# A change to a kernel

A Trainium2 kernel in raw Bass. Each change is traced through the code before it is run; then its result is given, and at the end why.

## The inputs

From the reference program:

~~~python
D_MODEL = 1024
BATCH = 1
SEQ = 256
DEPTH = 1
DEC_BATCH = 8
DEC_SEQ = 8
PAST_LEN = 2048
PAGE_SIZE = 128
SSD_D_INNER = D_MODEL
SSD_HEADDIM = 64
SSD_HEADS = SSD_D_INNER // SSD_HEADDIM
SSD_GROUPS = 2
SSD_STATE = 128
SSD_CONV = 4
SSD_CHUNK = 128
SSD_CONV_DIM = SSD_D_INNER + 2 * SSD_GROUPS * SSD_STATE
S5_WIDTH = D_MODEL
S5_GROUP = 16
S5_GROUPS = S5_WIDTH // S5_GROUP
S5_STATE = 64
IN_PROJ_SPLITS = (
    SSD_D_INNER,
    SSD_D_INNER + SSD_CONV_DIM,
    SSD_D_INNER + SSD_CONV_DIM + SSD_HEADS,
    SSD_D_INNER + SSD_CONV_DIM + SSD_HEADS + S5_WIDTH,
    SSD_D_INNER + SSD_CONV_DIM + SSD_HEADS + S5_WIDTH + D_MODEL,
)
IN_PROJ_DIM = SSD_D_INNER + SSD_CONV_DIM + SSD_HEADS + S5_WIDTH + 2 * D_MODEL
MEM_LEN = 256
MEM_HEADS = 4
MEM_HEAD_DIM = D_MODEL // MEM_HEADS
MOE_GROUPS = 4
MOE_EXPERTS_PER_GROUP = 8
MOE_TOP_K = 2
MOE_D_FF = D_MODEL // 2
NORM_EPS = 1e-6
kernel_name = 'hybrid_ssd_s5_memxattn_hmoe_step'
~~~

The reference program's inputs, by name, type and shape:

~~~text
x_prompt: float32 [1, 256, 1024]
x_sample: float32 [8, 8, 1024]
state_conv: float32 [1, 8, 3, 1536]
state_ssd: float32 [1, 8, 16, 64, 128]
state_s5_re: float32 [1, 8, 64, 64]
state_s5_im: float32 [1, 8, 64, 64]
cache_mem_k: float32 [1, 8, 256, 4, 256]
cache_mem_v: float32 [1, 8, 256, 4, 256]
mem_prompt: float32 [1, 256, 1024]
norm_mix_g: float32 [1, 1024]
w_in: float32 [1, 1024, 5648]
conv_w: float32 [1, 4, 1536]
conv_b: float32 [1, 1536]
ssd_dt_bias: float32 [1, 16]
ssd_a_log: float32 [1, 16]
ssd_d: float32 [1, 16]
ssd_norm_g: float32 [1, 1024]
w_ssd_branch: float32 [1, 1024, 1024]
s5_lambda_re: float32 [1, 64, 64]
s5_lambda_im: float32 [1, 64, 64]
s5_log_step: float32 [1, 64]
s5_b_re: float32 [1, 64, 64, 16]
s5_b_im: float32 [1, 64, 64, 16]
s5_c_re: float32 [1, 64, 16, 64]
s5_c_im: float32 [1, 64, 16, 64]
s5_d: float32 [1, 1024]
w_glu: float32 [1, 1024, 2048]
b_glu: float32 [1, 2048]
w_mix_out: float32 [1, 1024, 1024]
norm_mem_q_g: float32 [1, 1024]
norm_mem_kv_g: float32 [1, 1024]
w_mem_q: float32 [1, 1024, 1024]
w_mem_k: float32 [1, 1024, 1024]
w_mem_v: float32 [1, 1024, 1024]
w_mem_o: float32 [1, 1024, 1024]
norm_ffn_g: float32 [1, 1024]
w_router_group: float32 [1, 1024, 4]
b_router_group: float32 [1, 4]
w_router_expert: float32 [1, 1024, 32]
b_router_expert: float32 [1, 32]
w_exp_gate: float32 [1, 4, 8, 1024, 512]
w_exp_up: float32 [1, 4, 8, 1024, 512]
w_exp_down: float32 [1, 4, 8, 512, 1024]
norm_final_g: float32 [1024]
~~~

## The kernel

This version passes the check below. Parts that the changes do not touch are left out, as marked.

~~~python
from contextlib import ExitStack
import concourse.bass as bass
from concourse import mybir
F32 = mybir.dt.float32
F32R = mybir.dt.float32r
I32 = mybir.dt.int32
ACT = mybir.ActivationFunctionType
ALU = mybir.AluOpType
AX = mybir.AxisListType
P = 128
D = 1024
KT = D // P
NP, NS = 256, 64
T = NP + NS
NB, LS = 8, 8
ROWS = (128, 128, 64)
NC = 3
# ... lines 18 to 23 left out
MEM, MH, MD = 256, 4, 256
# ... lines 25 to 49 left out
def places():
    place, before_it = list(HOME), [None] * AHEAD
    kept = [m for m in range(AHEAD) if HOME[m] not in LENT]
    for m in range(AHEAD, NCH):
        p = kept.pop(0)
        place.append(place[p])
        before_it.append(p)
        kept.append(m)
    return place, before_it
PLACE, HELD_BY = places()
def phase_extras(i):
# ... lines 61 to 66 left out
    else:
        x["U0"] = ["X0.1"]
        x["U3"].append("T0")
# ... lines 70 to 86 left out
BLOCKS = (
# ... lines 88 to 94 left out
    + [(f"sb{i}", "w_ssd_branch", BLK * i) for i in range(2)]
# ... lines 96 to 115 left out
def plan():
# ... lines 117 to 127 left out
    for ft in range(KT):
# ... lines 129 to 131 left out
        if ft == 0:
            j.append("kk1")
# ... lines 134 to 136 left out
    j.append("z2")
    j += [f"ecs{q}" for q in range(4)]
    for c in range(NC):
        j += [f"tr{c}0", f"tr{c}1", f"tb{c}", f"cb{c}"]
    j += [f"cs{hd}" for hd in range(4)]
    j += ["s00", "s01", "h00a", "h00b"]
    for t in range(KT):
        if t + 2 < KT:
            j += [f"cs{2 * t + 4}", f"cs{2 * t + 5}"]
        j.append(f"yi{t}")
        if t < KT - 1:
            j += [f"h0{t + 1}a", f"h0{t + 1}b"]
        j += [f"yw{t}", f"ns{t}a", f"ns{t}b", f"yx{t}"]
    j += ["s10", "s11", "hl0", "hl1"]
    j += [f"ga{m}" for m in range(4)] + ["ss4", "ga4", "ssy"]
    j += [f"ga{m}" for m in range(5, KT)] + [f"gb{m}" for m in range(4)]
    j += [f"sb{m}" for m in range(KT)] + [f"gb{m}" for m in range(4, KT)]
    for h in range(2):
        j += [f"gv{m}" for m in range(4 * h, 4 * h + 4)] + [f"gg{m}" for m in range(4 * h, 4 * h + 4)]
    for u in range(4):
# ... lines 157 to 177 stand in the diff
    return j
PLAN = plan()
RB = 6
BANK = {job: (n % RB, n // RB) for n, job in enumerate(PLAN)}
assert len(BANK) == len(PLAN)
LAST = {f"{kind}{i}": f"{kind}{4 * i + 3}" for kind, n in (("u5", 2), ("xbc", 3), ("mk", 2)) for i in range(n)}
LAST.update({f"mv{i}": f"mv{2 * i + 1}" for i in range(2)})
SEMS = (
    "ld_vec ld_par ld_x ld_mem ld_small ld_s5 ld_b ld_st0 ld_st1 ld_st2 ld_st3 ld_k0 ld_k1 ld_k2 ld_v0 ld_v1 ld_v2 ld_h ld_fin "
    "dve act pool consts rows ss var rs0 xn s5w s5c s5par bmat btab rtab rot hprev sls ctab kbd xc convout "
    "u5_out u5_in "
    "zs dtx sp_e dt_ready cs_in wdec etot bblk zf ze csm mt y_done ysq yr yn glu_used "
    "whi wlo hn_hi hn_lo yb_hi yb_lo u5_hi u5_lo mrg_hi mrg_lo q_hi q_lo ao_hi ao_lo diag rsb ssq rsn tn wrg nmax prn nmax_s pexp_s sb_full ob_full osb zeroed lgT rt_lg nm rt_a rt_e rt_m rt_d rt_x window npass "
    "raw_rest unit_done half_done hg rsf fys sil hid sel selw side4 side5 side6 side7 got4 got5 got6 got7 y_a y_b pass_done fy "
        "out_kv out_s5 out_st0 out_st1 out_st2 out_st3 out_hl ss_fin out_y out_y0"
).split()
def layer(nc, a, o):
    ctx = ExitStack()
    with ctx:
        def sb(name, shape, dt=F32):
            return ctx.enter_context(nc.sbuf_tensor(name, shape, dt))
# ... lines 199 to 201 left out
        ring = sb("ring", [P, RING * 4096])
        work_at = (nc.sbuf_base + 31) // 32 * 32
        work = sb("work", [P, 23820])
        def rounded(name, at, cols):
            return nc.alloc_sbuf_tensor_at(name, [P, cols], F32R, offset=at)
        usplit = rounded("usplit", ring_at + 4 * SPLIT_AT, 4 * CH)
        ops = {at: rounded(f"ops{at}", work_at + 4 * at, KT * T) for at in (0, 2560, 9216, 13056, 15360, 15616, 18176)}
        slots = [ring[:, 4096 * i:4096 * (i + 1)] for i in range(RING)]
        def w(at, *dims):
            n = 1
            for d in dims:
                n *= d
            v = work[:, at:at + n]
            return view(v, dims)
        def r(at, *dims):
# ... lines 217 to 219 left out
            at += SPLIT_AT
            return view(ring[:, at:at + n], dims)
        def view(v, dims):
            names = "abcd"[:len(dims)]
            if len(dims) == 1:
                return v
            kw = {names[i]: dims[i] for i in range(len(dims) - 1)}
            return v.rearrange(f"p ({' '.join(names)}) -> p {' '.join(names)}", **kw)
        ident = sb("ident", [P, P])
        ones = sb("ones", [P, P])
        upto = sb("upto", [P, P])
        before = sb("before", [P, P])
        upto_s = sb("upto_s", [NS, NB, LS])
        same_s = sb("same_s", [NS, NB, LS])
        iota = sb("iota", [P, P + 1])
        half2 = sb("half2", [P, 2])
        sel16 = sb("sel16", [P, 4, 2])
        fold4 = sb("fold4", [P, HEADS])
        fold2 = sb("fold2", [P, NG + NG * NE])
        early = sb("early", [P, 2220])
        early_at = [0]
        def of_early(*dims):
# ... lines 242 to 244 left out
            at = early_at[0]
            early_at[0] += n
            return view(early[:, at:at + n], dims)
        lpow = of_early(2, Q + 1, NST)
        slp = of_early(2, NST)
        vec = sb("vec", [P, 124])
        lam = of_early(104)
        hglu = sb("hglu", [P, KT])
        e = sb("e", [P, 8, 2, NST])
        s5p = sb("s5p", [P, 16, NST])
        wdt = of_early(KT, 2 * HEADS)
        wr = sb("wr", [P, KT, NG + NG * NE])
        rbias = sb("rbias", [P, NG + NG * NE])
        dtb = of_early(HEADS)
        alog = of_early(HEADS)
        cst = of_early(CT, 3 * NB)
        last3 = of_early(CT, 27)
# ... lines 262 to 267 stand in the diff
        rs1 = sb("rs1", [P, 5])
        rs = sb("rs", [P, 5])
        comb = sb("comb", [P, NC, NE])
        np_i = sb("np_i", [P, 1], I32)
        win = sb("win", [P, 10])
        ranks = sb("ranks", [P, ES])
        psum = [ctx.enter_context(nc.psum_tensor(f"bank{i}", [P, 512], F32)) for i in range(8)]
        s = {n: sem(n) for n in SEMS}
        full = [sem(f"full{i}") for i in range(RB)]
        free = [sem(f"free{i}") for i in range(RB)]
        w_in_sem = [sem(f"w_slot{i}") for i in range(STAT_SLOTS)]
        raw_in = [sem(f"raw_in{i}") for i in range(LANES)]
        def bank(job):
            return psum[BANK[job][0]]
        def got(eng, job):
            b, turn = BANK[job]
            eng.wait_ge(full[b], turn + 1)
        def done(eng, job):
            b, turn = BANK[job]
            eng.wait_ge(free[b], turn + 1)
        def emptied(ins, job):
            ins.then_inc(free[BANK[job][0]], 1)
# ... lines 290 to 294 left out
        def unit_of(name, half=0):
            return 2 * (BIDX[name] - SPLIT0) + half
# ... lines 297 to 300 left out
        kT = w(5120, KT, MEM)
# ... lines 302 to 313 left out
        mnT = w(13056, KT, MEM)
        cmat = [ring[:, 8192 + 4608 * i:12800 + 4608 * i] for i in range(2)]
        btab = [view(v[:, 0:4096], (HST, 2, Q, S5K)) for v in cmat]
        ctab = [view(v, (HST, 2, Q + 1, S5K)) for v in cmat]
        bT = view(ring[:, 17408:21504], (HST, 2, P))
        cnat = view(ring[:, 17408:19456], (2, KT, 2, S5N))
        sin = view(ring[:, 21504:24064], (2, NST, NCK))
        memraw = view(ring[:, 21504:23552], (2, D))
        yT = [view(ring[:, 21504 + 1024 * i:22528 + 1024 * i], (Q, 4, 2, S5K)) for i in range(2)]
        sls = view(ring[:, 24064:24576], (2, NB * NST))
        kbd = [view(ring[:, 17408:21504], (4, Q, P)), w(13056, 4, Q, P)]
# ... lines 325 to 336 left out
        ctmp = [view(cmat[1][:, 0:2304], (HST, Q + 1, S5K)), w(9216, HST, Q + 1, S5K)]
        m1 = [view(v[:, 0:1024], (2, HST, PCK)) for v in cmat]
        m2 = [view(v[:, 1024:2048], (2, HST, PCK)) for v in cmat]
# ... lines 340 to 365 left out
        zT = view(ring[:, 8192:8192 + KT * T], (KT, T))
# ... lines 367 to 369 left out
        thB = [w(at, T) for at in (20736, 21056, 22656, 22976)] + [w(9216 + T * m, T) for m in range(4, KT)]
        val = w(11776, 4, T)
        th = [w(18176 + 320 * i, T) for i in range(2)]
        h = w(20736, NC, D)
        uhi = [usplit[:, 2 * CH * i:2 * CH * i + CH].rearrange("p (k n) -> p k n", k=KT) for i in range(2)]
        ulo = [usplit[:, 2 * CH * i + CH:2 * CH * (i + 1)].rearrange("p (k n) -> p k n", k=KT) for i in range(2)]
        def op(at):
            return view(ops[at][:, :], (KT, T))
        hn_hi, hn_lo = op(18176), op(0)
        yb_hi, yb_lo = op(9216), op(13056)
        u5_hi, u5_lo = (view(ops[at][:, :], (Q, KT, NCK)) for at in (13056, 2560))
        mrg_hi, mrg_lo = op(0), op(15616)
        q_hi, q_lo = op(18176), op(13056)
        ao_hi, ao_lo = op(0), op(15360)
        rsb = w(9216, T)
# ... lines 385 to 398 stand in the diff
        sel = [w(8704, NC, EX, ES), w(5120, NC, EX, ES)]
        selw = w(5504, NC, EX, ES)
        lgT = w(6144, T)
        gs = w(6144, TOPF)
        hh = w(6656, 4, P)
        hsq = w(3072, D)
        hhT = w(7168, 4, EX, ES)
        ysb = w(7680, D)
        wT = [w(19040 + T * i, T) for i in range(2)]
        plc = w(9088, NC, NG * NE)
        raw = ([work[:, at:at + CH] for at in (9216, 11264)] + [ring[:, at:at + CH] for at in (20480, 22528)]
               + [work[:, 13312:13312 + CH]]
               + [ring[:, at:at + CH] for at in (8192, 10240, 4096, 6144, 0, 2048, 12288, 14336, 16384, 18432)]
               + [work[:, 15360:15360 + CH]])
        home = dict(enumerate(raw)) | {"early": early[:, 0:CH], "xs": work[:, 4096:4096 + CH], "ysb": work[:, 6656:6656 + CH],
# ... lines 414 to 433 left out
        def _(sp):
# ... lines 435 to 440 left out
            def load_block(n):
# ... lines 442 to 445 left out
                elif m >= BIDX["z0"]:
                    sp.wait_ge(s["zf"], 1 if m == BIDX["z0"] else 5)
                elif m >= 0:
# ... lines 449 to 530 left out
                    src = a["w_exp_down"][0, i // 2, e_].rearrange("(p k) f -> p (k f)", p=P)
                src = src[:, CH * (half % 2):CH * (half % 2 + 1)]
                v, sem_ = home[PLACE[m]], raw_in[m // EX % LANES]
                if m // EX == LASTU:
                    sp.dma_start(columns(v, 0), columns(src, 0)).then_inc(sem_, 16)
                else:
                    sp.dma_start(v, src).then_inc(sem_, 16)
            def load_rest(m):
                src = a["w_exp_down"][0, NG - 1, EX + m % EX].rearrange("(p k) f -> p (k f)", p=P)
                sp.dma_start(columns(home[PLACE[m]], 1), columns(src[:, CH:2 * CH], 1)).then_inc(s["raw_rest"], 16)
            def left(m):
                at = PLACE[m]
                if at == "early":
                    got(sp, "hl1")
                elif at == 0:
                    sp.wait_ge(s["ob_full"], NB - 2)
                elif at == 2:
                    sp.wait_ge(s["ob_full"], NB - 1)
                elif at == "xs":
                    sp.wait_ge(s["ob_full"], NB)
                elif at == 7:
                    sp.wait_ge(s["wlo"], unit_of("o0") + 2)
                elif at == 9:
                    sp.wait_ge(s["wlo"], unit_of("o1") + 2)
                elif at == 11:
                    got(sp, f"o2{NC - 1}")
                elif at == 13:
                    got(sp, f"o3{NC - 1}")
                elif at == "wT":
                    sp.wait_ge(s["lgT"], 1)
            npass = passes(sp)
            with sp.Fori(0, npass) as rr:
                sp.wait_ge(s["pass_done"], rr + 1)
                for m in BEGIN:
                    left(m)
                    load_chunk(m)
# ... lines 567 to 669 left out
        def _(act):
# ... lines 671 to 677 left out
            for at, name in ((V_MIX, "norm_mix_g"), (V_SSD, "ssd_norm_g"), (V_Q, "norm_mem_q_g"), (V_KV, "norm_mem_kv_g"),
                             (V_FFN, "norm_ffn_g"), (V_D5, "s5_d"), (V_GLU, "b_glu")):
                k = a[name].shape[1] // P
                rows(vecrow[at:at + k], a[name][0].rearrange("(k p) -> k p", p=P), "ld_vec")
# ... lines 682 to 698 left out
            emptied(act.activation(rsb, bank("rx")[:, 0:T], ACT.Copy), "rx")
# ... lines 700 to 736 left out
            for job in STAGE:
                kind, m = job[:2], int(job[2:])
                got(act, job)
                if kind == "mk":
                    emptied(act.activation(kT[:, m], bank(job)[:, 0:MEM], ACT.Copy), job)
                elif kind == "mv":
                    emptied(act.activation(vm[:, m % 2, BLK * (m // 2):BLK * (m // 2 + 1)], bank(job)[:, :], ACT.Copy), job)
                elif kind == "bt":
# ... lines 745 to 871 left out
            def split_unit(u):
                if u < UNITS:
                    n = SPLIT0 + u // 2
                    act.wait_ge(w_in_sem[n % STAT_SLOTS], loads(n))
                    if u >= 2:
                        got(act, UNIT_LAST[u - 2])
                    act.activation(uhi[u % 2], unit_raw(u), ACT.Copy).then_inc(s["whi"], 1)
            got(act, "yi7")
            split_unit(0)
# ... lines 881 to 885 left out
            split_unit(1)
# ... lines 887 to 899 left out
            for m in range(KT):
                if m % 2 == 0 and m:
                    split_unit(unit_of("ga0") + m // 2 + 1)
# ... lines 903 to 917 left out
            for m in range(4):
                if m % 2 == 0:
                    split_unit(unit_of("gb0") + m // 2 + 1)
                gate_b(m)
            for i in range(4):
                split_unit(unit_of("sb0") + i + 1)
            for m in range(4, KT):
                if m % 2 == 0:
                    split_unit(unit_of("gb1") + m // 2 - 1)
# ... lines 927 to 933 left out
            for m in range(KT):
                if m % 4 == 0:
                    if m:
                        act.wait_ge(s["glu_used"], m)
                    for k in range(m, m + 4):
                        if k % 2 == 0:
                            split_unit(unit_of(f"gv{m // 4}") + (k - m) // 2 + 1)
# ... lines 941 to 943 left out
                if m % 2 == 0:
                    split_unit(unit_of(f"gg{m // 4}") + m % 4 // 2 + 1)
# ... lines 946 to 958 left out
            def rows_hi(k):
                got(act, f"fq{k}")
                act.activation(q_hi[:, k], bank(f"fq{k}")[:, 0:T], ACT.Copy, scale=vec[:, V_Q + k:V_Q + k + 1]).then_inc(
                    s["q_hi"], 1)
            for i in range(3):
                split_unit(unit_of("mx0") + i + 1)
# ... lines 965 to 969 left out
            split_unit(unit_of("q0"))
# ... lines 971 to 974 left out
            rows_hi(5)
            unit_squares("mx", 0, 3, 2)
            root(2)
            rows_hi(6)
            rows_hi(7)
            split_unit(unit_of("q0", 1))
            got(act, "rsb")
            emptied(act.activation(rsb, bank("rsb")[:, 0:T], ACT.Copy, scale=1.0 / 16), "rsb")
            def keys(b):
                for i in range(2):
                    got(act, f"kt{b}{2 * i}")
                    if b >= 2 and i == 0:
                        act.wait_ge(s["sb_full"], b - 1)
                    emptied(act.activation(kbT[b % 2][:, 4 * i:4 * i + 2].rearrange("p k m -> p (k m)"),
# ... lines 989 to 995 stand in the diff
                emptied(act.activation(pr[k % 2], bank(f"sc{k}")[:, 0:MEM], ACT.Exp, bias=att[:, k % 2, 0:1],
                                       accum_out=att[:, k % 2, 1:2]), f"sc{k}")
            def sample_exps(b):
                act.wait_ge(s["nmax_s"], b + 1)
                act.activation(spr[b % 2], psum[6][:, 0:MEM], ACT.Exp, bias=satt[:, b % 2, 0:1],
                               accum_out=satt[:, b % 2, 1:2]).then_inc(s["pexp_s"], 1)
# ... lines 1002 to 1025 stand in the diff
            attended(NP, T)
            def features(k):
                got(act, f"ft{k}")
                emptied(act.activation(tT[k], bank(f"ft{k}")[:, 0:T], ACT.Copy), f"ft{k}")
            for i in range(3):
                if i < 2:
                    split_unit(unit_of("o0") + i + 2)
                for c in range(NC):
                    unit_squares("o", 4 * NC, i, c)
                if i:
                    features(2 * i - 1)
            sqrt_table()
            unit_squares("o", 4 * NC, 3, 0)
            unit_squares("o", 4 * NC, 3, 1)
            features(5)
# ... lines 1041 to 1122 left out
        def _(pe):
            at = [0]
            def take(job):
                assert PLAN[at[0]] == job, (PLAN[at[0]], job)
                at[0] += 1
                b, turn = BANK[job]
                if turn:
                    pe.wait_ge(free[b], turn)
                return psum[b]
            def end(ins, job):
                ins.then_inc(full[BANK[job][0]], 1)
            def tr(out, in_, rows=P):
                return nc.tensor.transpose(out, in_, ident[0:rows, 0:rows])
# ... lines 1136 to 1157 left out
            def rows_of_x(b, k):
                for c in range(NC):
                    ins = tr(b[:, P * c:P * c + ROWS[c]], xt[0:ROWS[c], c, P * k:P * (k + 1)], ROWS[c])
                return ins
            pe.wait_ge(s["ld_x"], 32)
            for k in range(5):
                end(rows_of_x(take(f"x{k}"), k), f"x{k}")
                if k == 2:
                    pe.wait_ge(s["ld_vec"], 16 * 9)
                    tr(par[:, 0:124], vecrow[0:124], 124)
                    pe.wait_ge(s["rows"], 1)
                    for i in range(3):
                        tr(par[:, 124 + NST * i:124 + NST * (i + 1)], lamrow[0:NST, i], NST)
                    end(tr(par[:, 220:228], ddrow[0:KT], KT), "par")
# ... lines 1172 to 1180 left out
            def memory_in(c):
                pe.wait_ge(s["xn"], c + 3)
                for hf in range(2):
                    b = take(f"m{c}{hf}")
                    for j in range(4):
                        ins = tr(b[:, P * j:P * (j + 1)], xn[c][:, P * (4 * hf + j):P * (4 * hf + j + 1)])
# ... lines 1187 to 1203 left out
            for ri in range(2):
                for k in range(2):
                    ins = tr(b[:, 256 * ri + P * k:256 * ri + P * (k + 1)], st_nat[:, ri, k])
            end(ins, "s5h")
            b = take("cvs")
            for k in range(CT):
                ins = tr(b[:, 24 * k:24 * k + 24], cv_nat[0:24, P * k:P * (k + 1)], 24)
            end(ins, "cvs")
            for i in range(4):
                b = take(f"ct{i}")
                for k in range(2):
                    for ri in range(2):
                        ins = tr(b[:, P * (2 * k + ri):P * (2 * k + ri + 1)],
# ... lines 1217 to 1235 left out
            for job in STAGE:
                kind, m = job[:2], int(job[2:])
                if kind == "mk":
                    proj("mk", m, mnT, MEM)
                elif kind == "mv":
# ... lines 1241 to 1243 left out
                elif kind == "bt":
                    b = take(job)
                    pe.wait_ge(s["btab"], m // 8 + 1)
                    for k in range(2):
                        for ri in range(2):
                            st = 2 * m + k
                            ins = tr(b[:, P * (2 * k + ri):P * (2 * k + ri + 1)],
# ... lines 1251 to 1304 left out
            def chunk_sum(ft):
# ... lines 1306 to 1315 left out
                for i in range(Q):
                    ins = tr(b[:, NCK * i:NCK * (i + 1)], yT[ft % 2][0:NCK, Q - 1 - i].rearrange("p s h k -> p (s h k)"), NCK)
# ... lines 1318 to 1327 left out
            for m in range(2):
                for hf in range(2):
                    b = take(f"ko{m}{hf}")
                    for j in range(4):
                        ins = tr(b[:, P * j:P * (j + 1)], kT[:, 4 * hf + j, P * m:P * (m + 1)])
# ... lines 1333 to 1335 left out
            for ri in range(2):
                ins = tr(b[0:NST, P * ri:P * (ri + 1)], slp[:, ri])
# ... lines 1338 to 1340 left out
            for ri in range(2):
                for k in range(2):
                    ins = tr(b[:, P * (2 * ri + k):P * (2 * ri + k + 1)], sls[:, ri, P * k:P * (k + 1)])
# ... lines 1344 to 1346 left out
            for i in range(3):
                b = take(f"nc{i}")
                for j in range(4):
                    ins = tr(b[0:27, P * j:P * (j + 1)], last3[:, 4 * i + j])
# ... lines 1351 to 1383 left out
            for c in range(NC):
                R, c0 = ROWS[c], P * c
                for i in range(2):
                    b = take(f"tr{c}{i}")
                    for j in range(4):
                        ins = tr(b[0:R, P * j:P * (j + 1)], xcT[:, 4 * i + j, c0:c0 + R])
                    end(ins, f"tr{c}{i}")
                b = take(f"tb{c}")
                for g in range(2):
                    ins = tr(b[0:R, P * g:P * (g + 1)], xcT[:, 8 + g, c0:c0 + R])
# ... lines 1394 to 1414 left out
            def old_states(t):
                pe.wait_ge(s[f"ld_st{t % 4}"], 16 * (t // 4 + 1))
                for hf, k in (("a", 0), ("b", 4)):
                    b = take(f"h0{t}{hf}")
                    for j in range(4):
                        ins = tr(b[:, P * j:P * (j + 1)], hbuf[t % 4][:, k + j])
                    end(ins, f"h0{t}{hf}")
            old_states(0)
            for i in range(4):
                g = i // 2
                for t in (2 * i, 2 * i + 1):
# ... lines 1426 to 1458 left out
                    for hf in range(2):
                        ins = tr(b[:, P + 160 * hf:2 * P + 160 * hf], ywT[t % 2][:, P * hf:P * (hf + 1)])
# ... lines 1461 to 1466 left out
            for i in range(2):
                b = take(f"hl{i}")
                for j in range(4):
                    ins = tr(b[:, P * j:P * (j + 1)], hl[:, P * (4 * i + j):P * (4 * i + j + 1)])
                end(ins, f"hl{i}")
            def proj_split(kind, m, hi_, lo_, ready=None):
                job, u = f"{kind}{m}", unit_of(f"{kind}{m // 4}", m % 4 // 2)
                b = take(job)
                pe.wait_ge(s["wlo"], u + 1)
                for k in range(KT):
                    if ready:
                        pe.wait_ge(s[ready], k + 1)
                    wh, wl = (v[u % 2][:, k, P * (m % 2):P * (m % 2 + 1)] for v in (uhi, ulo))
                    nc.tensor.matmul(b[:, 0:T], wh, hi_[:, k], start=(k == 0), stop=False)
                    nc.tensor.matmul(b[:, 0:T], wh, lo_[:, k], start=False, stop=False)
                    ins = nc.tensor.matmul(b[:, 0:T], wl, hi_[:, k], start=False, stop=(k == KT - 1))
                end(ins, job)
            def tok_part(kind, i, c, hi_, lo_, b, k0, k1):
                R, u = ROWS[c], unit_of(f"{kind}0") + i
# ... lines 1486 to 1492 left out
            def tok_split(kind, i, c, hi_, lo_):
                job = f"{kind}{i}{c}"
                end(tok_part(kind, i, c, hi_, lo_, take(job), 0, KT), job)
            for m in range(KT):
# ... lines 1497 to 1507 left out
                proj_split("ga", m, hn_hi, hn_lo, "hn_lo" if m == 0 else None)
            for m in range(4):
                proj_split("gb", m, hn_hi, hn_lo)
            pe.wait_ge(s["yb_lo"], KT)
            for m in range(KT):
                proj_split("sb", m, yb_hi, yb_lo)
            for m in range(4, KT):
                proj_split("gb", m, hn_hi, hn_lo)
            pe.wait_ge(s["u5_lo"], 1)
            for i in range(2):
                for kind in ("gv", "gg"):
                    for m in range(4 * i, 4 * i + 4):
                        proj_split(kind, m, *(v.rearrange("p j t c -> p t j c") for v in (u5_hi, u5_lo)))
            def rows_in(k):
                b = take(f"fq{k}")
                for c in range(NC):
                    done(pe, f"mx{k // 2}{c}")
                    ins = tr(b[:, P * c:P * c + ROWS[c]], h[0:ROWS[c], c, P * k:P * (k + 1)], ROWS[c])
# ... lines 1526 to 1533 left out
            for i in range(4):
                for c in range(NC):
# ... lines 1536 to 1538 left out
                    if i or c == NC - 1:
                        tok_split("mx", i, c, mrg_hi, mrg_lo)
# ... lines 1541 to 1543 left out
            def queries(m, b, k0, k1):
                u = unit_of("q0", 0)
                pe.wait_ge(s["wlo"], u + 1)
                for k in range(k0, k1):
                    pe.wait_ge(s["q_lo"], k + 1)
                    wh, wl = (v[u % 2][:, k, P * m:P * (m + 1)] for v in (uhi, ulo))
                    nc.tensor.matmul(b[:, 0:T], wh, q_hi[:, k], start=(k == 0), stop=False)
                    nc.tensor.matmul(b[:, 0:T], wh, q_lo[:, k], start=False, stop=False)
                    ins = nc.tensor.matmul(b[:, 0:T], wl, q_hi[:, k], start=False, stop=(k == KT - 1))
                return ins
            b0 = take("q0")
# ... lines 1555 to 1557 left out
            b1 = take("q1")
            queries(1, b1, 0, 6)
            end(queries(0, b0, 6, KT), "q0")
            end(queries(1, b1, 6, KT), "q1")
            b = take("rsb")
            pe.wait_ge(s["diag"], 2)
            for c in range(NC):
                R = ROWS[c]
                ins = nc.tensor.matmul(b[:, P * c:P * c + R], ones[0:R, :], diag[0:R, c, 0:R], start=True, stop=True)
            end(ins, "rsb")
            def keys(bb):
                K = kv[bb % 3][:, 0]
                pe.wait_ge(s[f"ld_k{bb % 3}"], 16 * (bb // 3 + 1))
                for i in range(4):
                    b = take(f"kt{bb}{i}")
                    for k in range(2):
                        for m in range(2):
# ... lines 1575 to 1583 stand in the diff
                for i in range(2):
                    ins = nc.tensor.matmul(b[:, 0:MEM], qT[:, 2 * hd + i, P * c:P * (c + 1)], kT[:, 2 * hd + i],
                                           start=(i == 0), stop=(i == 1))
                end(ins, f"sc{k}")
            def sample_scores(bb):
                for i in range(4):
                    done(pe, f"kt{bb}{i}")
                if bb:
                    pe.wait_ge(s["pexp_s"], bb)
                cols = slice(NP + LS * bb, NP + LS * (bb + 1))
                for hd in range(MH):
                    for k in range(2):
                        ins = nc.tensor.matmul(psum[6][32 * hd:32 * hd + LS, 0:MEM], qT[:, 2 * hd + k, cols],
                                               kbT[bb % 2][:, 2 * hd + k], start=(k == 0), stop=(k == 1))
                ins.then_inc(s["sb_full"], 1)
            def sample_out(bb):
                b = take(f"ot{bb}")
                pe.wait_ge(s["osb"], bb + 1)
# ... lines 1602 to 1611 stand in the diff
                    scores(k + 1)
                b = take(f"pt{k}")
                pe.wait_ge(s["prn"], k + 1)
                for i in range(2):
                    ins = tr(b[:, P * i:P * (i + 1)], pr[k % 2][:, P * i:P * (i + 1)])
# ... lines 1617 to 1627 stand in the diff
                done(pe, f"pt{k}")
                for dt_i in range(2):
                    for i in range(2):
                        ins = nc.tensor.matmul(b[:, P * dt_i:P * (dt_i + 1)],
# ... lines 1632 to 1637 stand in the diff
                    pe.wait_ge(s["osb"], k)
                for h_ in range(MH):
                    for i in range(2):
                        ins = nc.tensor.matmul(psum[7][32 * h_:32 * h_ + LS, 0:MD], spT[k % 2][:, i, 32 * h_:32 * h_ + LS],
                                               V[:, i, MD * h_:MD * (h_ + 1)], start=(i == 0), stop=(i == 1))
# ... lines 1643 to 1648 stand in the diff
                for c in range(NC):
                    done(pe, f"o{k // 2}{c}")
                    ins = tr(b[:, P * c:P * c + ROWS[c]], h[0:ROWS[c], c, P * k:P * (k + 1)], ROWS[c])
                end(ins, f"ft{k}")
            def logits(k):
                done(pe, f"ft{k}")
                if k == 0:
                    pe.wait_ge(s["osb"], NB)
                r0 = 64 * (k % 2)
                ins = nc.tensor.matmul(psum[6][r0:r0 + NG + NG * NE, 0:T], wr[:, k], tT[k], start=(k < 2), stop=(k >= KT - 2))
                if k == KT - 1:
                    ins.then_inc(s["lgT"], 1)
            pe.wait_ge(s["wrg"], 1)
            for i in range(4):
                for c in range(NC):
                    if i == 0:
                        pe.wait_ge(s["ao_lo"], c + 1)
                    if i == 3 and c == NC - 1:
                        features(4)
# ... lines 1668 to 1674 stand in the diff
                if 0 < i < 3:
                    features(2 * i - 2)
                    features(2 * i - 1)
            logits(4)
            logits(5)
            features(6)
            features(7)
            logits(6)
            logits(7)
            b = take("lg")
            pe.wait_ge(s["rt_lg"], 1)
            for c in range(NC):
                R = ROWS[c]
                ins = nc.tensor.matmul(b[0:R, 64 * c:64 * c + NG + NG * NE], lgT[0:64 + NG + NG * NE, P * c:P * c + R],
                                       fold2[0:64 + NG + NG * NE, :], start=True, stop=True)
# ... lines 1690 to 1706 left out
            assert at[0] == len(PLAN)
# ... lines 1708 to 1711 left out
            with pe.Fori(0, npass) as rr:
# ... lines 1713 to 1786 left out
                def weights_in(i):
                    b = side(f"W{i}")
                    pe.wait_ge(s["selw"], rr * NQ + (i + 1))
                    for c in range(NC):
                        R = ROWS[c]
                        ins = tr(b[:, P * c:P * c + R], selw[0:R, c].rearrange("p x n -> p (x n)"), R)
                    full_(ins, f"W{i}")
                def turn(i):
                    b = side(f"T{i}")
                    pe.wait_ge(s["hid"], rr * NQ + (i + 1))
                    for j in range(4):
                        ins = tr(b[:, P * j:P * (j + 1)], hh[:, j])
# ... lines 1799 to 1814 left out
                for i in range(NQ + 1):
                    for c in PHASE:
                        if c[0] == "U" and i < NQ:
                            gate_up(i, int(c[1]))
                        elif c[0] == "E" and i:
# ... lines 1820 to 1828 left out
        def _(dve):
# ... lines 1830 to 1887 left out
            for k in (0, 1, 2, 3, 4, 6, 7, 5):
# ... lines 1889 to 1891 left out
                ins = STT(out=hnT[:, k], in0=src[:, 0:T], scalar=vec[:, V_MIX + k:V_MIX + k + 1], in1=rsb,
# ... lines 1893 to 2092 left out
            for c in range(NC):
                R = ROWS[c]
                for i in range(2):
                    job = f"tr{c}{i}"
# ... lines 2097 to 2158 left out
            def split_unit(u):
                if u < UNITS:
                    dve.wait_ge(s["whi"], u + 1)
                    TT(ulo[u % 2], unit_raw(u), uhi[u % 2].bitcast(F32), ALU.subtract).then_inc(s["wlo"], 1)
            def low(part, high, whole, v, count):
                dve.wait_ge(s[part + "_hi"], count)
                TT(v(high[1]), v(whole), v(high[0]).bitcast(F32), ALU.subtract).then_inc(s[part + "_lo"], 1)
            split_unit(0)
            dve.wait_ge(s["zf"], 5)
            for k in range(KT):
                low("hn", (hn_hi, hn_lo), hnT, lambda x: x[:, k], k + 1)
            split_unit(1)
# ... lines 2171 to 2173 left out
            split_unit(2)
            split_unit(3)
# ... lines 2176 to 2183 left out
            for m in range(KT):
                STT(out=y[:, m], in0=y[:, m], scalar=vec[:, V_SSD + m:V_SSD + m + 1], in1=rb, op0=ALU.mult, op1=ALU.mult)\
                    .then_inc(s["yn"], 1)
                if m == 3:
                    split_unit(4)
            for m in range(KT):
                low("yb", (yb_hi, yb_lo), y, lambda x: x[:, m], m + 1)
            split_unit(5)
            split_unit(6)
            for m in range(KT):
                if m % 2 == 0:
                    split_unit(unit_of("sb0") + m // 2 + 1)
                got(dve, f"sb{m}")
                done(dve, f"ga{m}")
                emptied(STT(out=mrg[:, m], in0=mrg[:, m], scalar=1.0, in1=bank(f"sb{m}")[:, 0:T], op0=ALU.add, op1=ALU.mult),
                        f"sb{m}")
            done(dve, "sb7")
            split_unit(unit_of("gb1", 1))
            low("u5", (u5_hi, u5_lo), u5T, lambda x: x, 1)
            split_unit(unit_of("gv0", 0))
            for m in range(KT):
                if m % 4 == 0:
                    for i in range(2):
                        split_unit(unit_of(f"gv{m // 4}") + i + 1)
                if m % 2 == 0:
                    split_unit(unit_of(f"gg{m // 4}") + m % 4 // 2 + 1)
                if m:
                    low("mrg", (mrg_hi, mrg_lo), mrg, lambda x: x[:, m - 1], m)
# ... lines 2212 to 2216 left out
            low("mrg", (mrg_hi, mrg_lo), mrg, lambda x: x[:, KT - 1], KT)
            dve.wait_ge(s["ld_h"], 32)
            def rows_lo(k):
                dve.wait_ge(s["q_hi"], k + 1)
                got(dve, f"fq{k}")
                ins = STT(out=q_lo[:, k], in0=bank(f"fq{k}")[:, 0:T], scalar=vec[:, V_Q + k:V_Q + k + 1],
                          in1=q_hi[:, k].bitcast(F32), op0=ALU.mult, op1=ALU.subtract)
                ins.then_inc(s["q_lo"], 1)
                dve.wait_ge(s["q_lo"], k + 1)
# ... lines 2226 to 2231 left out
            for i in range(4):
                split_unit(unit_of("mx0") + i + 1)
# ... lines 2234 to 2244 left out
            rows_lo(6)
            rows_lo(7)
            dve.wait_ge(s["var"], 3)
            dve.wait_ge(s["rs0"], 3)
            newton(slice(0, NC))
            for c in range(NC):
                ins = TS(diag[:, c], ident[:, :], rs[:, c:c + 1], None, ALU.mult)
            ins.then_inc(s["diag"], 1)
            dve.memset(psum[6][:, :], 0.0)
            dve.memset(psum[7][:, :], 0.0).then_inc(s["zeroed"], 1)
            def keys(b):
                for i in range(2):
                    job = f"kt{b}{2 * i + 1}"
                    got(dve, job)
                    if b >= 2 and i == 0:
# ... lines 2260 to 2273 stand in the diff
            def normalized(k):
                v = att[:, k % 2]
# ... lines 2276 to 2281 stand in the diff
                emptied(dve.tensor_copy(aoT[:, 2 * hd:2 * hd + 2, P * c:P * (c + 1)],
                                        bank(f"ao{k}")[:, 0:256].rearrange("p (k l) -> p k l", k=2)), f"ao{k}")
            def sample_out(b):
                got(dve, f"ot{b}")
                emptied(dve.tensor_copy(
                    aoT[:, :, NP + LS * b:NP + LS * (b + 1)].rearrange("p (h k) l -> p k h l", k=2),
                    bank(f"ot{b}")[:, 0:256].rearrange("p (k h l) -> p k h l", k=2, h=MH)[:, :, :, 0:LS]), f"ot{b}")
# ... lines 2289 to 2303 stand in the diff
                    keys(k + 1)
                head_out(k)
                v = satt[:, k % 2]
                dve.wait_ge(s["pexp_s"], k + 1)
                q(dve.reciprocal(v[:, 2:3], v[:, 1:2]))
                dve.wait_ge(s["ob_full"], k + 1)
# ... lines 2310 to 2317 stand in the diff
            def features(k):
                got(dve, f"ft{k}")
                emptied(dve.tensor_copy(tT[k], bank(f"ft{k}")[:, 0:T]), f"ft{k}")
            dve.memset(rtl, 0.0)
            for i in range(4):
                if i:
                    split_unit(unit_of("o0") + i + 1)
                for c in range(NC):
                    R, job = ROWS[c], f"o{i}{c}"
                    if i == 3 and c == NC - 1:
                        features(4)
                    got(dve, job)
                    v = h[0:R, c, 256 * i:256 * (i + 1)]
                    emptied(TT(v, v, bank(job)[0:R, 0:256], ALU.add), job)
                if 0 < i < 3:
# ... lines 2333 to 2505 left out
_OUTS = [
    ("yp", (1, NP, D)), ("ys", (NB, LS, D)), ("cvp", (1, 1, 3, CD)), ("ssdp", (1, 1, HEADS, HD, STATE)),
    ("rep", (1, 1, S5G, S5N)), ("imp", (1, 1, S5G, S5N)), ("mk", (1, 1, MEM, MH, MD)), ("mv", (1, 1, MEM, MH, MD)),
# ... lines 2509 to 2526 left out
~~~

## The check

Each version is built for the chip and then run in the instruction-level simulator with its race detector on. The run must end, and the outputs must be finite and agree with the reference within bounds. A version can fail by a data race, a semaphore race, a deadlock, NaN or inf, wrong values, a read of memory that it has not written, or a refusal by the build. The simulator fills memory that was never written with NaN and refuses most reads of bytes that still belong to an earlier tile.

## Change 1, to the kernel above

~~~diff
--- before.py
+++ after.py
@@ -157,21 +157,22 @@
         j += [f"mx{u}{c}" for c in range(NC - (u == 3))]
         if u:
             j += [f"fq{2 * u - 2}", f"fq{2 * u - 1}"]
-    j += [f"mx3{NC - 1}", "q0", "fq6", "fq7", "q1", "rsb"] + [f"q{m}" for m in range(2, KT)]
-    j += ["sc0"] + [f"kt0{i}" for i in range(4)]
+    j += [f"mx3{NC - 1}", "q0", "fq6", "fq7", "q1", "rsb"] + [f"q{m}" for m in range(2, 6)]
+    j += [f"kt0{i}" for i in range(4)] + ["sc0", "q6", "q7"]
     for k in range(NB):
         if k < NB - 1:
             j.append(f"sc{k + 1}")
         j.append(f"pt{k}")
         if k:
-            j.append(f"ot{k - 1}")
-        j.append(f"sp{k}")
+            j += [f"ot{k - 1}", f"sp{k}"]
         if k < NB - 1:
             j += [f"kt{k + 1}{i}" for i in range(4)]
         j.append(f"ao{k}")
-    j.append(f"ot{NB - 1}")
+        if k == 0:
+            j.append("sp0")
+    j += ["o00", f"ot{NB - 1}"]
     for u in range(4):
-        j += [f"o{u}{c}" for c in range(NC - (u == 3))]
+        j += [f"o{u}{c}" for c in range(u == 0, NC - (u == 3))]
         if u:
             j += [f"ft{2 * u - 2}", f"ft{2 * u - 1}"]
     j += [f"o3{NC - 1}", "ft6", "ft7", "lg", "rk"]
@@ -262,6 +263,7 @@
         ss = sb("ss", [P, 5])
         ssp = sb("ssp", [P, NC, 4])
         g2 = sb("g2", [P, KT])
+        attv = sb("attv", [P, 8])
         var = sb("var", [P, 5])
         rs0 = sb("rs0", [P, 5])
         tab = sb("tab", [P, 1])
@@ -385,14 +387,14 @@
         diag = w(9536, NC, P)
         qT = w(2560, KT, T)
         kv = [view(slots[5], (2, 2, D)), view(ring[:, 8192:12288], (2, 2, D)), w(9216, 2, 2, D)]
-        kbT = [w(13312, KT, MEM), w(0, KT, MEM)]
+        kbT = [w(0, KT, MEM), w(13312, KT, MEM)]
         aoT = w(15360, KT, T)
         pr = [w(17920 + 256 * i, MEM) for i in range(2)]
         pT = [w(18432 + 256 * i, 2, P) for i in range(2)]
         spr = [w(18944 + 256 * i, MEM) for i in range(2)]
         spT = [w(19456 + 256 * i, 2, P) for i in range(2)]
         oS = w(19968, MEM)
-        att, satt = w(20224, 2, 4), w(20232, 2, 4)
+        att, satt = view(attv[:, :], (2, 4)), w(20232, 2, 4)
         tn = w(0, NC, KT, P)
         tT = [w(18296 + T * k, T) for k in range(KT - 1)] + [w(8704, T)]
         xs = [w(3072 + D * i, KT, EX, ES) for i in range(2)]
@@ -989,7 +991,6 @@
                                            bank(f"kt{b}{2 * i}")[:, :], ACT.Copy), f"kt{b}{2 * i}")
             for i in range(1, 4):
                 split_unit(unit_of("q0") + i + 1)
-            split_unit(unit_of("o0", 1))
             keys(0)
             def exps(k):
                 act.wait_ge(s["nmax"], k + 1)
@@ -1002,24 +1003,31 @@
             def attended(c0, c1):
                 act.activation(ao_hi[:, :, c0:c1], aoT[:, :, c0:c1], ACT.Copy).then_inc(s["ao_hi"], 1)
             exps(0)
-            sample_exps(0)
             for k in range(NB):
                 got(act, f"pt{k}")
                 if k >= 2:
                     got(act, f"ao{k - 2}")
                 emptied(act.activation(pT[k % 2].rearrange("p m l -> p (m l)"), bank(f"pt{k}")[:, 0:256], ACT.Copy), f"pt{k}")
+                if k == 0:
+                    exps(1)
+                    keys(1)
+                    sample_exps(0)
                 got(act, f"sp{k}")
                 if k >= 2:
                     act.wait_ge(s["ob_full"], k - 1)
                 emptied(act.activation(spT[k % 2].rearrange("p m l -> p (m l)"), bank(f"sp{k}")[:, 0:256], ACT.Copy), f"sp{k}")
-                if k < NB - 1:
+                if 0 < k < NB - 1:
                     exps(k + 1)
                     keys(k + 1)
-                    sample_exps(k + 1)
-                else:
-                    act.wait_ge(s["sb_full"], NB)
+                if k == NB - 2:
+                    act.wait_ge(s["sb_full"], NB - 1)
                     done(act, "ao3")
                     attended(0, P)
+                if k < NB - 1:
+                    sample_exps(k + 1)
+                    if k == 1:
+                        split_unit(unit_of("o0", 1))
+                else:
                     done(act, f"ao{NB - 1}")
                     attended(P, NP)
             done(act, f"ot{NB - 1}")
@@ -1575,9 +1583,8 @@
                             ft = 2 * i + k
                             ins = tr(b[:, 256 * k + P * m:256 * k + P * (m + 1)], K[:, m, P * ft:P * (ft + 1)])
                     end(ins, f"kt{bb}{i}")
-            for m in range(2, KT):
+            for m in range(2, 6):
                 proj_split("q", m, q_hi, q_lo)
-            done(pe, "q7")
             def scores(k):
                 c, hd = divmod(k, MH)
                 b = take(f"sc{k}")
@@ -1602,10 +1609,18 @@
                 for k in range(2):
                     ins = tr(b[:, P * k:P * (k + 1)], oS[:, P * k:P * (k + 1)])
                 end(ins, f"ot{bb}")
+            def sample_weights(k):
+                b = take(f"sp{k}")
+                pe.wait_ge(s["pexp_s"], k + 1)
+                for i in range(2):
+                    ins = tr(b[:, P * i:P * (i + 1)], spr[k % 2][:, P * i:P * (i + 1)])
+                end(ins, f"sp{k}")
+            keys(0)
+            done(pe, "q1")
             scores(0)
-            keys(0)
-            pe.wait_ge(s["zeroed"], 1)
-            sample_scores(0)
+            for m in (6, 7):
+                proj_split("q", m, q_hi, q_lo)
+            done(pe, "q3")
             for k in range(NB):
                 hd, V = k % MH, kv[k % 3][:, 1]
                 if k < NB - 1:
@@ -1617,11 +1632,11 @@
                 end(ins, f"pt{k}")
                 if k:
                     sample_out(k - 1)
-                b = take(f"sp{k}")
-                pe.wait_ge(s["pexp_s"], k + 1)
-                for i in range(2):
-                    ins = tr(b[:, P * i:P * (i + 1)], spr[k % 2][:, P * i:P * (i + 1)])
-                end(ins, f"sp{k}")
+                    sample_weights(k)
+                else:
+                    done(pe, "q7")
+                    pe.wait_ge(s["zeroed"], 1)
+                    sample_scores(0)
                 if k < NB - 1:
                     keys(k + 1)
                 b = take(f"ao{k}")
@@ -1632,6 +1647,8 @@
                                                vm[:, i, MD * hd + P * dt_i:MD * hd + P * (dt_i + 1)], pT[k % 2][:, i],
                                                start=(i == 0), stop=(i == 1))
                 end(ins, f"ao{k}")
+                if k == 0:
+                    sample_weights(0)
                 done(pe, f"sp{k}")
                 pe.wait_ge(s[f"ld_v{k % 3}"], 16 * (k // 3 + 1))
                 if k:
@@ -1643,6 +1660,8 @@
                 ins.then_inc(s["ob_full"], 1)
                 if k < NB - 1:
                     sample_scores(k + 1)
+            pe.wait_ge(s["ao_lo"], 1)
+            tok_split("o", 0, 0, ao_hi, ao_lo)
             sample_out(NB - 1)
             def features(k):
                 b = take(f"ft{k}")
@@ -1668,7 +1687,8 @@
                         features(5)
                         logits(2)
                         logits(3)
-                    tok_split("o", i, c, ao_hi, ao_lo)
+                    if i or c:
+                        tok_split("o", i, c, ao_hi, ao_lo)
                 if i == 2:
                     logits(0)
                     logits(1)
@@ -2260,14 +2280,6 @@
                         dve.wait_ge(s["sb_full"], b - 1)
                     emptied(dve.tensor_copy(kbT[b % 2][:, 4 * i + 2:4 * i + 4].rearrange("p k m -> p (k m)"),
                                             bank(job)[:, :]), job)
-            split_unit(unit_of("q0", 1))
-            done(dve, "rsb")
-            for m in range(KT):
-                if m % 2 == 0 and m:
-                    split_unit(unit_of("q0") + m // 2 + 1)
-                got(dve, f"q{m}")
-                emptied(TT(qT[:, m], bank(f"q{m}")[:, 0:T], rsb, ALU.mult), f"q{m}")
-            split_unit(unit_of("o0", 1))
             def minus_max(v, src, name):
                 q(dve.reduce_max(v[:, 3:4], src[:, 0:MEM], AX.X))
                 TS(v[:, 0:1], v[:, 3:4], -1.0, None, ALU.mult).then_inc(s[name], 1)
@@ -2276,6 +2288,19 @@
                 done(dve, f"sc{k}")
                 q(dve.reciprocal(v[:, 2:3], v[:, 1:2]))
                 TS(pr[k % 2], pr[k % 2], v[:, 2:3], None, ALU.mult).then_inc(s["prn"], 1)
+            split_unit(unit_of("q0", 1))
+            done(dve, "rsb")
+            for m in range(KT):
+                if m == 6:
+                    keys(0)
+                    got(dve, "sc0")
+                    minus_max(att[:, 0], bank("sc0"), "nmax")
+                if m % 2 == 0 and m:
+                    split_unit(unit_of("q0") + m // 2 + 1)
+                if m == 6:
+                    normalized(0)
+                got(dve, f"q{m}")
+                emptied(TT(qT[:, m], bank(f"q{m}")[:, 0:T], rsb, ALU.mult), f"q{m}")
             def head_out(k):
                 c, hd = divmod(k, MH)
                 got(dve, f"ao{k}")
@@ -2289,15 +2314,16 @@
             def sample_max(b):
                 dve.wait_ge(s["sb_full"], b + 1)
                 minus_max(satt[:, b % 2], psum[6], "nmax_s")
-            got(dve, "sc0")
-            minus_max(att[:, 0], bank("sc0"), "nmax")
-            keys(0)
-            sample_max(0)
             for k in range(NB):
-                normalized(k)
+                if k:
+                    normalized(k)
+                if k == NB - 1:
+                    low("ao", (ao_hi, ao_lo), aoT, lambda x: x[:, :, 0:P], 1)
                 if k < NB - 1:
                     got(dve, f"sc{k + 1}")
                     minus_max(att[:, (k + 1) % 2], bank(f"sc{k + 1}"), "nmax")
+                if k == 0:
+                    sample_max(0)
                 if k:
                     sample_out(k - 1)
                 if k < NB - 1:
@@ -2310,8 +2336,9 @@
                 TS(oS, psum[7][:, 0:MD], v[:, 2:3], None, ALU.mult).then_inc(s["osb"], 1)
                 if k < NB - 1:
                     sample_max(k + 1)
+                    if k == 1:
+                        split_unit(unit_of("o0", 1))
                 else:
-                    low("ao", (ao_hi, ao_lo), aoT, lambda x: x[:, :, 0:P], 1)
                     low("ao", (ao_hi, ao_lo), aoT, lambda x: x[:, :, P:NP], 2)
             sample_out(NB - 1)
             low("ao", (ao_hi, ao_lo), aoT, lambda x: x[:, :, NP:T], 3)
~~~

### Trace

1. The hunks, in order.
- PLAN: only q2..q5 precede kt00..kt03, then sc0, q6, q7. sp0 moves behind ao0, and o00 moves ahead of ot7.
- `attv` [P, 8] is added (32 bytes per partition), and `att` moves there.
- The two `kbT` buffers swap: even b at work 0..2048, odd b at 13312..15360.
- ACT: the `o0` half 1 split moves to k==1. exps(1) and keys(1) precede sample_exps(0). `attended(0, P)` moves to k==6.
- PE: kt0 and sc0 run before q6/q7, with waits on q1, q3 and q7. `sample_weights` is split out, and o00 is issued early.
- DVE: the qT loop absorbs keys(0), the first maximum and normalized(0). The first `low("ao")` moves to the start of k==7.

2. Does the PE order match the PLAN assertion? PE takes q2..q5, kt00..kt03, sc0, q6, q7, then sc1, pt0, kt10..kt13, ao0, sp0. Trip 1 takes sc2, pt1, ot0, sp1, kt20..kt23, ao1. Trip 7 takes pt7, ot6, sp7, ao7, then o00 and ot7. `range(u == 0, ...)` gives o01, o02, and `if i or c` skips the same job. The orders agree and the job count is unchanged.

3. Banks, with q0 numbered 0: fq6 1, fq7 2, q1 3, rsb 4, q2..q5 5..8, kt00..kt03 9..12, sc0 13, q6 14, q7 15, sc1 16, pt0 17, kt10..kt13 18..21, ao0 22, sp0 23. Job n needs job n-6 emptied.
- kt00 needs q1 and kt03 needs q3. sc0 needs q4, and q6 needs q5. DVE empties all of these before its m==6 stop.
- q7 needs kt00 (ACT keys(0)); sc1 needs kt01 (DVE keys(0)). Neither needs q6 or q7.
- kt11 needs sc0, freed by exps(0). kt12 and kt13 need q6 and q7. ao0 needs sc1, freed by exps(1), which now precedes ACT's wait for sp0. sp0 needs pt0.

4. Can DVE's m==6 stop deadlock? It waits for kt01, kt03 and sc0. sc0 waits `done(pe, "q1")` and q4's bank, both met. normalized(0) waits for sc0 emptied. ACT gets there through keys(0) and `exps(0)`, needing nmax 1, already issued. q6 needs the unit A+3 low part, with A = unit_of("q0"). DVE splits it at m==4. Unit A+4 at m==6 waits for ACT's high split, which needs q5 and comes before ACT's keys(0). No cycle here.

5. First trip. DVE issues nmax 2, then sample_max(0) waits sb_full 1. PE reaches sample_scores(0) after pt0, whose prn 1 is already set by normalized(0). DVE keys(1) needs kt11 and kt13, while ACT keys(1) takes kt10 and kt12. ACT then sees nmax_s 1 and gives pexp_s 1. PE takes sp0 and reaches ob_full 1. DVE writes osb 1 and waits sb_full 2, which PE's sample_scores(1) gives using pexp_s 1. The ring closes without a cycle.

6. Middle trip, k=2: sc3 33, pt2 34, ot1 35, sp2 36, kt30..kt33 37..40, ao2 41. kt32 needs sc3, freed by exps(3) after ACT copies sp2; sp2 was issued earlier by PE. kt31 needs ao1, kt33 needs pt2, and ao2 needs ot1. Last: sc7 69, ao6 77, pt7 78, sp7 80, ao7 81. o00 is 82 and needs kt73 (76); ot7 is 83 and needs ao6. o12 is 88 and needs o00, which DVE empties after `sample_out(NB - 1)`. That wait needs only ot7. Closed.

7. Do early writes hit the q operands still read by q6/q7? q_hi is 18176..20736 and q_lo 13056..15616. kbT[0] is 0..2048; its former tenant mrg_hi was last read by mx matmuls. Under the Trainium skill's TensorE page matmuls complete in program order, so kt0 completion covers them. pr[0] is 17920..18176, ending where q_hi begins. The old att at 20224 lay inside q_hi; `attv` does not. pr[1], pT[0], spr and spT are written only after sc1 or later, and PE issues sc1 after q7. kbT[1] at 13312 is written after kt10, also later. Closed.

8. Is qT complete when read? scores(0) uses rows 0,1 after q1. scores(1) uses rows 2,3 after `done(pe, "q3")`. `done(pe, "q7")` precedes sample_scores(0) and scores(2). Closed. Each new `done` names one turn of a bank whose successor cannot be taken until it is emptied, so no other increment can stand in for it.

9. Buffer reuse. keys(2) rewrites kbT[0] after sb_full 1, and keys(3) rewrites kbT[1] after sb_full 2. Odd b ends at 7, even b at 6. `attended(0, P)` writes ao_hi (0..2560), over kbT[0]. It waits sb_full 7, the completion of sample_scores(6), so the swap is what makes this early write possible. ao3 covers the four heads of the first 128 columns. DVE's `low` waits ao_hi 1 and rewrites only those columns in place; later head and sample copies use other columns.

10. Weight units. A+5 (`o0` half 1) is split at k==1 on both engines. ACT's split follows q7's completion; DVE's waits whi. o00 needs A+4 only, and its buffer is not replaced until A+6, behind A+4's last job. The `UNIT_LAST` table is left out. The later `left` wait for place 7 names unit_of("o0")+2, still the right count.

11. Who loads work 13312 next? `raw` entry 4 is that range, now the odd buffer, whose last reader is sample_scores(7), issued after ob_full 7. `left` has no branch for place 4, so its protection would have to come from an earlier chunk's wait. With only ob_full 7 ahead of it, the load would race; with the "xs" wait (ob_full 8) ahead, it is ordered. HOME and BEGIN are left out. The same holds for the kv[2] load over rsb at 9216, whose SP wait is left out. Neither is decided.

12. Operands. `attv` is fp32 SBUF with [P, 1] slices, written by minus_max before exps reads them; the accumulator output precedes the reciprocal through `done(sc)`. The kt and o matmuls keep their forms.

13. Printed lines show matching job order, satisfiable bank waits and closed operand lifetimes. The riskiest new access is the early ao_hi write over kbT[0], closed by `act.wait_ge(s["sb_full"], NB - 1)`. The remaining risk is a race between an expert-weight load at 13312 and sample_scores(7), resting on left-out lines. The forecast is a pass, with that reserve.

Verdict before the run: it passes the check (chance of passing: 68 in 100).

### Result

The version failed with a data race.

~~~text
RaceCondition: Single-core race (core 0)
WRITE(work) without proper synchronization with prior op READ(work) which is PE instruction #3079, but this WRITE is only synchronized with PE instructions through #3071. The current op is SDMA packets on HWDGE queue of SP (qSPDynamicHW) engines 0,1,2,3,4,5,6,7,8,9,10,11,12,13,14,15 (#93 on engine 0).
Prior Instruction I-5764 :  PE Matmult out=[dt.float32@bank6_set+49152:[[512, 8], [1, 256]]] in=[dt.float32@work_set+15104:[[23820, 128], [1, 256]], dt.float32@work_set+5112:[[23820, 128], [1, 8]]] start_tensor_calc=False stop_tensor_calc=True tile_size=(128, 32) tile_position=(0, 96)  update:S[sb_full]++1
Current Instruction I-214 :  SP DMACopy out=[dt.float32@work_set+13312:[[23820, 128], [1, 2048]]] in=[dt.float32@in_w_exp_gate_dram_set+526336:[[4096, 128], [1, 2048]]] queue=qSPDynamicHW mode=Copy oob_is_err=True cce_op=AluOpType.bypass single_packet=False ant_dge_precooked=True  update:S[raw_in1]+=16
~~~

## Trying a fix

Step 11 foresaw this. SP's I-214 loads work 13312; PE #3079 reads kbT[1]'s last row, 15104, for sb_full 8. SP's ordering ends at #3071, eight matmuls earlier: ob_full 7. The kbT swap set it off. Waiting in the chunk loader covers every caller.

~~~diff
--- before.py
+++ after.py
@@ -534,4 +534,6 @@
                 src = src[:, CH * (half % 2):CH * (half % 2 + 1)]
                 v, sem_ = home[PLACE[m]], raw_in[m // EX % LANES]
+                if PLACE[m] == 4:
+                    sp.wait_ge(s["sb_full"], NB)
                 if m // EX == LASTU:
                     sp.dma_start(columns(v, 0), columns(src, 0)).then_inc(sem_, 16)
~~~

Count NB of sb_full is attached to the last read of kbT[1], so every load into place 4 now follows it. sample_scores(7) needs pexp_s 7 and kt7, both reached before SP's ordering point ob_full 7, so the wait should not close a cycle; repeated waits stay satisfied. The main risk is a second race hidden behind this one, in a left-out load or in the early ao_hi writes. Chance of passing: 85 in 100.

The patched version passed the check.

The pass confirms that the missing order was between the place 4 load and `sample_scores(7)`; it was not run on a chip. The wait cures the fault; it holds back that load and whatever SP issues after it until those matmuls are done. The try also says that kt7 is reached before `ob_full` 7. Its transposes are issued by then, but `sample_scores(7)` waits for the banks to be emptied, and ACT's copies of kt70 and kt72 come after its copy of sp6, with no order against `ob_full` 7. In the printed lines those copies wait for no later load of SP's, so the wait still closes no cycle there. "Covers every caller" and "every load into place 4" go further than the printed lines show: the body's header is left out, and `load_rest` also writes `home[PLACE[m]]` without the wait. `left`, which holds the other places' waits, is another place to mend.

## Why change 1 failed

A load may overwrite a range whose last reader is a compute instruction of another engine only when it is ordered after that reader, by a wait that counts that reader or an instruction ordered after it. Before the swap, that reader was `sample_scores(6)`, issued before the matmuls that raise `ob_full` to 7. A chip is exposed too: the Trainium skill's DMA page has only the issuing sequencer wait on semaphores, so expert weights can replace keys still being read. Wrong values there were not run.

The trace in hindsight. Step 11 named the pair and the outcome, then left the case undecided. Step 13 kept it as the remaining risk but forecast a pass, as if a later wait were likely to come first.

The printed thresholds pointed the other way. Each follows the last reader of its place. Place 0 (9216) is the first half of `kv[2]`, a buffer last used at k = 5, and waits `NB - 2`. Place 2 (ring 20480) is the first half of `kv[0]`, a buffer last used at k = 6, and waits `NB - 1`. Place 4 comes two entries later in `raw`, while "xs", with `NB`, is added after it; the order of the loads themselves is left out. A cover that was enough for b = 6 was likely one trip short for b = 7.

Step 13 named the `ao_hi` write as riskiest, though step 9 had already closed it. The doubt in step 11 over `rsb` under the `kv[2]` load is no fault the check sees: the patched version leaves it unchanged and passes. The bank counts of steps 3 and 6 recount correctly.

To carry over. When a change moves a buffer or makes its last reader later, as a swap of the two halves of an alternating buffer does, find the last reader of each byte range again and compare it with the wait before the next load into that range, above all where that load has no wait of its own.
